# A change to a kernel

A Trainium2 kernel in Tile for eight cores. Each change is traced through the code before it is run; then its result is given, and at the end why.

## The inputs

From the reference program:

~~~python
D_MODEL = 1024
BATCH = 1
SEQ = 512
DEPTH = 2
CHUNK = 64
Q_BLOCK = 128
EPS = 1e-6
SSD_HEAD_DIM = 64
SSD_WIDTH = D_MODEL // 2
SSD_HEADS = SSD_WIDTH // SSD_HEAD_DIM
SSD_GROUPS = 2
SSD_STATE = 64
CONV_WIDTH = 4
XBC_WIDTH = SSD_WIDTH + 2 * SSD_GROUPS * SSD_STATE
POOL_WINDOWS = (2, 4, 8, 16)
POOL_GROUPS = len(POOL_WINDOWS)
POOL_WIDTH = D_MODEL // 4
POOL_GROUP_DIM = POOL_WIDTH // POOL_GROUPS
SB_HEAD_DIM = 64
SB_WIDTH = D_MODEL // 4
SB_HEADS = SB_WIDTH // SB_HEAD_DIM
MIX_WIDTH = SSD_WIDTH + POOL_WIDTH + SB_WIDTH
IN_WIDTH = SSD_WIDTH + XBC_WIDTH + SSD_HEADS + POOL_WIDTH + 3 * SB_WIDTH
PEER_HEADS = 8
PEER_TOPK = 16
N_KEYS = 128
N_EXPERTS = N_KEYS * N_KEYS
PEER_QDIM = 256
PEER_HALF = PEER_QDIM // 2
PEER_BLOCK = 128
kernel_name = "hybrid_ssd_pool_stickbreak_peer"
_drawn_inputs = setup_float32
def setup_float32(seed: int = 0):
    key = jax.random.key(0)
    ks = jax.random.split(key, 22)
    L, D = DEPTH, D_MODEL
    f32 = jnp.float32
    nrm = jax.random.normal
    dt0 = jnp.exp(jax.random.uniform(ks[9], (L, SSD_HEADS), f32,
                                     float(np.log(1e-3)), float(np.log(1e-1))))
    return {
        'x': nrm(ks[0], (BATCH, SEQ, D), f32),
        'c': nrm(ks[1], (BATCH, D), f32),
        'ada_w': nrm(ks[2], (L, D, 6 * D), f32) * (0.5 * D ** -0.5),
        'ada_b': nrm(ks[3], (L, 6 * D), f32) * 0.01,
        'mix_norm_g': 1.0 + 0.05 * nrm(ks[4], (L, D), f32),
        'ffn_norm_g': 1.0 + 0.05 * nrm(ks[5], (L, D), f32),
        'w_in': nrm(ks[6], (L, D, IN_WIDTH), f32) * D ** -0.5,
        'conv_w': nrm(ks[7], (L, CONV_WIDTH, XBC_WIDTH), f32) * CONV_WIDTH ** -0.5,
        'conv_b': nrm(ks[8], (L, XBC_WIDTH), f32) * 0.01,
        'dt_bias': dt0 + jnp.log(-jnp.expm1(-dt0)),
        'a_log': jnp.log(jax.random.uniform(ks[10], (L, SSD_HEADS), f32, 1.0, 16.0)),
        'd_skip': 1.0 + 0.05 * nrm(ks[11], (L, SSD_HEADS), f32),
        'ssd_norm_g': 1.0 + 0.05 * nrm(ks[12], (L, SSD_WIDTH), f32),
        'pool_w': nrm(ks[13], (L, POOL_GROUPS, POOL_GROUP_DIM, POOL_GROUP_DIM), f32) * POOL_GROUP_DIM ** -0.5,
        'pool_scale': 1.0 + 0.1 * nrm(ks[14], (L, POOL_WIDTH), f32),
        'w_out': nrm(ks[15], (L, MIX_WIDTH, D), f32) * MIX_WIDTH ** -0.5,
        'peer_wq': nrm(ks[16], (L, D, PEER_HEADS * PEER_QDIM), f32) * D ** -0.5,
        'peer_keys': nrm(ks[17], (L, PEER_HEADS, 2, N_KEYS, PEER_HALF), f32) * PEER_HALF ** -0.5,
        'peer_u': nrm(ks[18], (L, N_EXPERTS, D), f32) * D ** -0.5,
        'peer_v': nrm(ks[19], (L, N_EXPERTS, D), f32),
        'final_norm_g': 1.0 + 0.05 * nrm(ks[20], (D,), f32),
    }
def setup_float32(seed=0):
    import zlib
    import numpy as np
    out = dict(_drawn_inputs(seed))
    spreads = {}
    factors = {'conv_b': 3.489}
    for name, (base, spread) in spreads.items():
        noise = np.random.default_rng([zlib.crc32(name.encode()), seed]).standard_normal(out[name].shape)
        drawn = base * np.exp(spread * noise) if base else spread * noise
        out[name] = jnp.asarray(drawn.astype(out[name].dtype))
    for name, factor in factors.items():
        out[name] = (out[name] * factor).astype(out[name].dtype)
    return out
def setup_inputs():
    return {k: jnp.asarray(v).astype(jnp.bfloat16) for k, v in setup_float32(0).items()}
~~~

## The kernel

This version passes the check below. Parts that the changes do not touch are left out, as marked.

~~~python
import ml_dtypes
import numpy as np
from concourse import bass, mybir
BF = mybir.dt.bfloat16
F32 = mybir.dt.float32
F16 = mybir.dt.float16
I32 = mybir.dt.int32
AF = mybir.ActivationFunctionType
ALU = mybir.AluOpType
AX = mybir.AxisListType
RG = [list(range(8))]
ALL = ("core_a", "core_b", "hbm")
EPS = 1e-6
NL = 2
WC = 482
# ... lines 16 to 52 left out
def kernel(tc, ins, outs, dbg=None):
    nc = tc.nc
    V, A, P, T, S = nc.vector, nc.scalar, nc.gpsimd, nc.tensor, nc.sync
# ... lines 56 to 71 left out
    with ExitStack() as es:
        es.enter_context(tc.manual_schedule(engines={ET.PE, ET.Activation, ET.DVE, ET.Pool, ET.SP}))
        cp = es.enter_context(tc.sbuf_pool(name="cst", bufs=1))
        wp = es.enter_context(tc.sbuf_pool(name="wts", bufs=1))
        up = es.enter_context(tc.sbuf_pool(name="ust", bufs=6))
        sp = es.enter_context(tc.sbuf_pool(name="act", bufs=1))
        s2 = es.enter_context(tc.sbuf_pool(name="act2", bufs=2))
        pp = es.enter_context(tc.psum_pool(name="ps", bufs=8))
        def bank(shape, dt=F32, name="b"):
            return pp.tile(shape, dt, name=name, tag="b")
        c_col = cp.tile([128, 1], BF, name="c_col")
        S.dma_start(out=c_col[:], in_=ins["c"][:, :].rearrange("o p -> p o"))
        cb = cp.tile([128, 1280], F16, name="cb")
# ... lines 85 to 87 left out
        st2 = cp.tile([96, 128], BF, name="st2")
        A.dma_start(out=st2[:], in_=ins["ada_b"][:, :].rearrange("l (k p) -> (l k) p", p=128))
        st1 = cp.tile([40, 128], BF, name="st1")
        P.dma_start(out=st1[0:16, :], in_=ins["mix_norm_g"][:, :].rearrange("l (k p) -> (l k) p", p=128))
        P.dma_start(out=st1[16:32, :], in_=ins["ffn_norm_g"][:, :].rearrange("l (k p) -> (l k) p", p=128))
        P.dma_start(out=st1[32:40, :], in_=ins["final_norm_g"][:].rearrange("(k p) -> k p", p=128))
# ... lines 94 to 104 left out
        def u_load(l, n=1, g=False):
            for _ in range(n):
                j = nld[l]
                if j >= 16:
                    return
                nld[l] += 1
                un = up.tile([128, 1024], BF, name="un")
                if g:
                    gate(un[0:1, 0:1])
                S.dma_start(out=un[:], in_=ins["peer_u"][l, 128 * j : 128 * j + 128, :])
                ust[l, j] = un
        epst = cp.tile([128, 1], F32, name="epst")
        V.memset(epst[:], EPS)
        ones1 = cp.tile([128, 128], F16, name="ones1")
        V.memset(ones1[:], 1.0)
        cond = cp.tile([128, 1], BF, name="cond")
        A.activation(cond[:], c_col[:], AF.Silu)
        tw = cp.tile([128, 1], F32, name="tw")
        def sqrt_table():
            A.activation(tw[:], epst[:], AF.Sqrt)
        sqrt_table()
        hd = cp.tile([128, 3, NL], BF, name="hd")
        for n, nm in enumerate(("dt_bias", "a_log", "d_skip")):
            A.dma_start(out=hd[:, n, :], in_=ins[nm][:, :].rearrange("l o -> o l").partition_broadcast(128))
        mod = cp.tile([128, NL, 48], F32, name="mod")
        adab = cp.tile([128, 96], F32, name="adab")
        identb = cp.tile([128, 128], BF, name="identb")
        V.tensor_copy(identb[:], cb[:, 0:128])
        def mod_mm(t, cnt, o):
            pm = bank([128, cnt])
            for j in range(cnt):
                T.matmul(pm[:, j : j + 1], lhsT=t[:, o + 128 * j : o + 128 * j + 128], rhs=cond[:], start=True, stop=True)
            sb = cp.tile([128, 48], F32, name="modp")
            V.tensor_copy(sb[:, 0:cnt], pm[:])
            rc = cp.tile([128, 8 * 48], F32, name="modr")
# ... lines 140 to 142 left out
        def mod_fin(rv, dst, bsl, cnt):
            red = cp.tile([128, 48], F32, name="modd")
            V.tensor_reduce(red[:, 0:cnt], rv.rearrange("p r f -> p f r"), axis=AX.X, op=ALU.add)
            V.tensor_add(dst, red[:, 0:cnt], adab[:, bsl])
        rva = mod_mm(ada0, 16, 0)
        pb = bank([128, 96], BF)
        T.transpose(pb[:], st2[:], identb[0:96, 0:96])
        V.tensor_copy(adab[:], pb[:])
        pg = bank([128, 40], BF)
        T.transpose(pg[:], st1[:], identb[0:40, 0:40])
        gv = cp.tile([128, 40], F32, name="gv")
        V.tensor_copy(gv[:], pg[:])
        def gate(t):
            P.memset(t, 0.0)
        cs1 = cp.tile([10, 128], BF, name="cs1")
        cs2 = cp.tile([10, 128], BF, name="cs2")
        V.memset(cs2[:], 0.0)
        cw = ins["conv_w"][:, :, :].rearrange("l k c -> (l k) c")
        cbias = ins["conv_b"]
        S.dma_start(out=cs1[0:8, 0:64], in_=cw[:, bass.ds(pid * 64, 64)])
        S.dma_start(out=cs1[8:10, 0:64], in_=cbias[:, bass.ds(pid * 64, 64)])
        S.dma_start(out=cs1[0:8, 64:128], in_=cw[:, bass.ds((pid // 4) * 64 + 512, 64)])
        S.dma_start(out=cs1[8:10, 64:128], in_=cbias[:, bass.ds((pid // 4) * 64 + 512, 64)])
        S.dma_start(out=cs2[0:8, 64:128], in_=cw[:, bass.ds((pid // 4) * 64 + 640, 64)])
        S.dma_start(out=cs2[8:10, 64:128], in_=cbias[:, bass.ds((pid // 4) * 64 + 640, 64)])
        pband = cp.tile([128, 2, 144], BF, name="pband")
        S.dma_start(out=pband[:], in_=pool_d[bass.ds(pid // 2, 1), :, :].rearrange("o p (k t) -> (o p) k t", k=2))
        cf = cp.tile([128, 256], F32, name="cf")
        psc = cp.tile([128, NL], BF, name="psc")
        pw = cp.tile([64, NL, 32], BF, name="pw")
        st3 = cp.tile([16, 64], BF, name="st3")
        kn = [cp.tile([128, 2, 128], BF, name=f"kn{l}") for l in range(NL)]
# ... lines 175 to 183 left out
        def fill(l, engs):
            for e in engs:
                j = ntr[l]
                if j >= 16:
                    return
                ntr[l] += 1
                un = ust.pop((l, j))
                pu = bank([128, 8, 128], BF)
                for k in range(8):
                    T.transpose(pu[:, k, :], un[:, 128 * k : 128 * k + 128], identb[:])
                dst = UT[:, :, 128 * j : 128 * j + 128]
                if e == "V":
                    V.tensor_copy(dst, pu[:])
                else:
                    A.copy(dst, pu[:])
        vts = [None, None]
        nv = [0, 0]
        def v_alloc(l):
            vts[l] = wp.tile([128, 16, 1024], BF, name=f"vt{l}", tag="vt")
        def v_load(l, n=1):
            if vts[l] is None:
                return
            for _ in range(n):
                j = nv[l]
                if j >= 16:
                    return
                nv[l] += 1
                S.dma_start(out=vts[l][:, j, :], in_=ins["peer_v"][l, 128 * j : 128 * j + 128, :])
        wo = [None, None]
        wq = [None, None]
        def load_wo(l):
            t = wo[l] = wp.tile([128, 8, 1024], BF, name=f"wo{l}", tag="wo")
            gate(t[0:1, 0, 0:1])
# ... lines 217 to 227 left out
        px = bank([128, 8, 64], BF)
        for k in range(8):
            T.transpose(px[:, k, :], x_own[:, 128 * k : 128 * k + 128], identb[0:64, 0:64])
        xT = cp.tile([128, 8, 64], F32, name="xT")
        sq = sp.tile([128, 8, 64], F16, name="sq")
        A.activation(sq[:], px[:], AF.Square)
        V.tensor_copy(xT[:], px[:])
        psn0 = bank([128, 64])
        for k in range(8):
            T.matmul(psn0[:], lhsT=ones1[:], rhs=sq[:, k, :], start=(k == 0), stop=(k == 7))
        def bcn(a, n=8, t=64):
            return a.unsqueeze(2).to_broadcast([128, n, t])
        TS = [slice(0, 32), slice(32, 64), slice(0, 64)]
        def rstd(psn, t=64):
            sd = sp.tile([128, 64], F32, name="sd")
            A.activation(sd[:, 0:t], psn[:], AF.Sqrt, scale=1.0 / 1024, bias=epst[:])
            rs = sp.tile([128, 64], F32, name="rs")
            V.reciprocal(rs[:, 0:t], sd[:, 0:t])
            return rs
        xa = sp.tile([128, 8, 64], F32, name="xa")
        xh = sp.tile([128, 8, 64], F16, name="xh")
        def xa_part(a, m0, m1, h=2):
            t = 64 if h == 2 else 32
            P.tensor_mul(xa[:, m0:m1, TS[h]], xT[:, m0:m1, TS[h]], bcn(a[:, m0:m1], m1 - m0, t))
        sd0 = sp.tile([128, 64], F32, name="sd")
        A.activation(sd0[:], psn0[:], AF.Sqrt, scale=1.0 / 1024, bias=epst[:])
        wl = []
        SEGS = [(0, 64, 512, 1), (64, 64, 1024, 4), (128, 64, 0, 1), (192, 64, 1152, 4), (256, 64, 1544, 2), (320, 64, 1800, 2), (384, 64, 1288, 2), (448, 32, 2056, 1), (480, 1, 1280, 1), (481, 1, 1280, 1)]
        def win_exchange(l, tag, engs):
            r = win_raw[l]
            ws = (sp if tag == "act" else wp).tile([128, 8, WC], BF, name="ws", tag=tag)
            for (o, n, src, rep), e in zip(SEGS, engs):
                if rep == 1:
                    d, s_ = ws[:, :, o : o + n], r[:, src : src + 8 * n].rearrange("p (s n) -> p s n", n=n)
                else:
                    d = ws[:, :, o : o + n].rearrange("p (s b) n -> p s b n", b=rep)
                    s_ = r[:, src : src + (8 // rep) * n].rearrange("p (s n) -> p s n", n=n).unsqueeze(2).to_broadcast([128, 8 // rep, rep, n])
                if e == "V":
                    V.tensor_copy(d, s_)
                elif e == "A":
                    A.copy(d, s_)
                else:
                    P.tensor_copy(d, s_)
            wl.append(wp.tile([128, 8, WC], BF, name=f"wl{l}", tag="wl"))
            a2a(wl[l][:], ws[:], "w")
        win_exchange(0, "act", "VVAAVVPPPP")
        rs0 = sp.tile([128, 64], F32, name="rs")
        V.reciprocal(rs0[:], sd0[:])
        for h, E in enumerate((V, P)):
            E.tensor_mul(xa[:, :, TS[h]], xT[:, :, TS[h]], rs0[:, TS[h]].unsqueeze(1).to_broadcast([128, 8, 32]))
        AB = {}
        def ab(l, w, gcol, shs, scs):
            a = cp.tile([128, 8], F32, name=f"A{l}{w}")
            V.scalar_tensor_tensor(a[:], mod[:, l, scs : scs + 8], 1.0, gv[:, gcol : gcol + 8], op0=ALU.add, op1=ALU.mult)
# ... lines 282 to 284 left out
        hf_cur = [None]
        def hf_dst(h):
            if hf_cur[0] is None:
                hf_cur[0] = sp.tile([128, 2, 8, 256], F16, name="hf")
            return hf_cur[0][:, h].rearrange("p k (r t) -> p k r t", r=8)
        def hk_done():
            t = hf_cur[0]
            hf_cur[0] = None
            return [t[:, :, k, :] for k in range(8)]
        def scale_half(h, l, w, rs, mode=None):
            hb = sp.tile([128, 8, 32], F16, name=f"hb{h}")
            a, sh = AB[l, w]
            E = P if mode == "P" else V
            if mode is None:
                V.tensor_mul(xa[:, :, TS[h]], xa[:, :, TS[h]], rs.unsqueeze(1).to_broadcast([128, 8, 32]))
            else:
                E.tensor_mul(xa[:, :, TS[h]], xa[:, :, TS[h]], bcn(a[:], 8, 32))
            E.tensor_add(hb[:], xa[:, :, TS[h]], bcn(sh, 8, 32))
            return hb
        def norm_half(l, w, psn, h):
            rs = rstd(psn, 32)
            hb = scale_half(h, l, w, rs[:, 0:32])
            coll(hf_dst(h), hb[:], "repeat", "R p k t -> S p k R t")
        def norm_gather(l, w, psn, first=False):
            if first:
                hbs = [scale_half(h, l, w, None, "V") for h in range(2)]
            else:
                rs = rstd(psn)
                hbs = [scale_half(h, l, w, rs[:, TS[h]]) for h in range(2)]
            ds = [hf_dst(h) for h in range(2)]
            with tc.collective(replica_groups=RG, shared_outs=ds, sems=2) as cc:
                incs = [cc.remote_dma_broadcast_einops(ds[h], hbs[h][:], remote_sem=cc.sems[h], repeat="R p k t -> S p k R t") for h in range(2)]
                for h in range(2):
                    cc.wait_inc(cc.sems[h], incs[h], acquire=[ds[h]])
            return hk_done()
        hk = norm_gather(0, 0, None, True)
        gate(cb[0:1, 128:129])
        S.dma_start(out=cb[:, 128:1280], in_=bfc_d[:, 128:1280])
        S.dma_start(out=cf[:], in_=fc_d[:, :])
        S.dma_start(out=psc[64:96, :], in_=ins["pool_scale"][:, :].rearrange("l d -> d l"))
        S.dma_start(out=pw[:], in_=ins["pool_w"][:, 0, :, :].rearrange("l c d -> c l d"))
        S.dma_start(out=st3[:], in_=ins["ssd_norm_g"][:, :].rearrange("l (k p) -> (l k) p", p=64))
        for l in range(NL):
            S.dma_start(out=kn[l][:], in_=ins["peer_keys"][l, 0, :, :, :].rearrange("i k d -> k i d"))
        gate(ada0[0:1, 2048:2049])
        for o in range(2048, 6144, 1024):
            S.dma_start(out=ada0[:, o : o + 1024], in_=ins["ada_w"][0, :, o : o + 1024])
# ... lines 332 to 346 stand in the diff
                for j in range(4):
                    V.tensor_scalar(dg[:, h, j, :], ident, cv[:, h, 4 * l + j : 4 * l + j + 1], None, op0=ALU.mult)
            return dg
        dg0 = mk_dg(0)
        ssg = cp.tile([64, 16], F32, name="ssg")
        hdf = cp.tile([128, 3, NL], F32, name="hdf")
        V.tensor_copy(hdf[:], hd[:])
        aneg = cp.tile([128, NL], F32, name="aneg")
        A.activation(aneg[:], hdf[:, 1, :], AF.Exp)
        V.tensor_scalar_mul(aneg[:], aneg[:], -1.0)
        dsk = cp.tile([64, NL, 64], F16, name="dsk")
        for l in range(NL):
            V.tensor_scalar(dsk[:, l, :], ident[0:64, 0:64], hdf[0:64, 2, l : l + 1], None, op0=ALU.mult)
        pcol = cp.tile([128, NL], F32, name="pcol")
        V.tensor_copy(pcol[64:96, :], psc[64:96, :])
        kT = cp.tile([128, NL, 2, 128], F16, name="kT")
        iota8 = cp.tile([128, 128, 8], F16, name="iota8")
# ... lines 364 to 396 stand in the diff
            dAb, Ed = EA[:, 0].rearrange("p a b -> p (a b)").bitcast(F16).rearrange("p (z a b) -> p z a b", z=2, a=4), EA[:, 1]
# ... lines 398 to 406 stand in the diff
            zs = []
            for i in range(4):
                z = bank([128, wd[i]])
# ... lines 410 to 437 stand in the diff
                for d in range(1, 4):
                    T.matmul(pac[:, d:4], lhsT=triext[:, 128:256], rhs=hl[:, z, 0 : 4 - d], start=False, stop=(z == 1 and d == 3), skip_group_check=True)
            Ac = sp.tile([128, 2, 4], F32, name="Ac")
            V.tensor_copy(Ac[:, 0, :], pac[:])
            V.tensor_scalar_mul(Ac[:, 1, :], pac[:], -1.0)
            pab = bank([128, 512])
            for t in range(4):
                for z in range(2):
                    T.matmul(pab[:, 128 * t : 512], lhsT=dAb[:, z, t, :], rhs=triext[:, 0 : 512 - 128 * t], start=(t == 0 and z == 0), stop=(t == 3 and z == 1), skip_group_check=True)
            for i in range(4):
                V.scalar_tensor_tensor(Ed[:, i, :], pab[:, 128 * i : 128 * i + 128], Ac[:, 0, i : i + 1], ssdmask, op0=ALU.subtract, op1=ALU.min)
            ysend = sp.tile([128, 512], F16, name="ysend")
            for i in range(4):
                z = zs[i]
                T.matmul(z[:, 0:128], lhsT=ident, rhs=maskneg, start=False, stop=False, skip_group_check=True)
# ... lines 453 to 467 stand in the diff
            xdt = sp.tile([128, 4, 64], F16, name="xdt")
            V.tensor_mul(xdt[:], ptr[:], dt[:].unsqueeze(2).to_broadcast([128, 4, 64]))
            for i in range(4):
# ... lines 471 to 485 stand in the diff
                (r_,) = cc.sems
                n = 0
                for h in range(2):
                    n += cc.remote_dma_broadcast_einops(yr[:, :, TS[h]], ysend[:, 256 * h : 256 * h + 256].rearrange("p (s t) -> p s t", s=8), remote_sem=r_, rearrange="R p S t -> S p R t")
# ... lines 490 to 497 stand in the diff
            A.activation(sq[:, m0:m1, TS[h]], xT[:, m0:m1, TS[h]], AF.Square)
            if isinstance(a, tuple):
                xa_part(AB[a][0], m0, m1, h)
            else:
                P.tensor_mul(xh[:, m0:m1, TS[h]], xT[:, m0:m1, TS[h]], bcn(a[:, m0:m1], m1 - m0, 32))
        def ones_mm(psn, m0, m1, h=2):
            for k in range(m0, m1):
                T.matmul(psn[:], lhsT=onesb, rhs=sq[:, k, TS[h]], start=(k == 0), stop=(k == 7), skip_group_check=True)
        def fin_mm(psn, pf, m0, m1, h):
            for k in range(m0, m1):
# ... lines 508 to 515 stand in the diff
            for g in range(2):
                for j in range(4):
                    T.matmul(pn[:, g, :], lhsT=onesb[0:64, 0:64], rhs=ysq[:, 4 * g + j, :], start=(j == 0), stop=(j == 3))
# ... lines 519 to 526 stand in the diff
            for q in range(4):
                pw_ = bank([128, 2, 64])
                for m in range(2):
                    for c in range(8):
                        T.matmul(pw_[:, m, :], lhsT=wo[l][:, c, 256 * q + 128 * m : 256 * q + 128 * m + 128], rhs=yr[:, c, :], start=(c == 0), stop=(c == 7))
                resid(pw_[:], l, 16, 2 * q, 2 * q + 2, a)
                if q > 1:
                    ones_mm(psn, 2 * q - 4, 2 * q - 2)
            ones_mm(psn, 4, 6)
            ones_mm(psn, 6, 8)
            return psn
        RECT = [(0, 1, 16, 0), (1, 2, 8, 16), (2, 4, 5, 24), (4, 8, 3, 34), (8, 16, 1, 46)]
        NCAND = 54
        def ffn(l, hk, vt, a_next, early, vpre, vend):
            qT = sp.tile([128, 2, 512], F16, name="qT", tag="qy")
            pq = [bank([128, 512]), bank([128, 512])]
            for h in range(2):
                hs = slice(256 * h, 256 * h + 256)
                for i in range(2):
                    for k in range(8):
                        T.matmul(pq[i][:, hs], lhsT=wq[l][:, k, 128 * i : 128 * i + 128], rhs=hk[k][:, h, :], start=(k == 0), stop=(k == 7), skip_group_check=True)
            A.copy(qT[:, 0, :], pq[0][:])
            V.tensor_copy(qT[:, 1, :], pq[1][:])
            act = sp.tile([128, 16, 512], F16, name="act")
            up_ = {}
            def U(j, half=None):
                if half != 1:
                    up_[j] = bank([128, 512])
                for k in range(8) if half is None else range(4 * half, 4 * half + 4):
                    T.matmul(up_[j][:].rearrange("p (h c) -> p h c", h=2), lhsT=UT[:, k, 128 * j : 128 * j + 128], rhs=hk[k], start=(k == 0), stop=(k == 7), skip_group_check=True)
                if half != 0:
                    A.activation(act[:, j, :], up_.pop(j)[:], AF.Gelu)
# ... lines 559 to 561 left out
            for h in range(2):
                psc_ = bank([128, 2, 2, 128])
                for t in range(2):
                    for i in range(2):
                        T.matmul(psc_[:, t, i, :], lhsT=qT[:, i, 256 * h + 128 * t : 256 * h + 128 * t + 128], rhs=kT[:, l, i, :], start=True, stop=True)
                V.scalar_tensor_tensor(
# ... lines 568 to 570 left out
                    iota_i.unsqueeze(1).to_broadcast([128, 4, 128]),
# ... lines 572 to 576 left out
            xe = 4 if l == 0 else 5
            for j in range(1, xe):
                U(j)
                early(j)
            for t in range(4):
                scr = [s2.tile([128, 128], F32, name="scr") for _ in range(2)]
# ... lines 583 to 594 left out
            code = sp.tile([128, 4, NCAND], I32, name="code")
            for a0, a1_, nb, o in RECT:
                na = a1_ - a0
                def vw(x, f):
                    return x[:, :, a0:a1_].unsqueeze(3).to_broadcast([128, 4, na, nb]) if f else x[:, :, 0:nb].unsqueeze(2).to_broadcast([128, 4, na, nb])
# ... lines 600 to 604 left out
            V.tensor_sub(cand[:], cand[:], mx[:].unsqueeze(2).to_broadcast([128, 4, NCAND]))
            V.scalar_tensor_tensor(cand[:].bitcast(I32), cand[:].bitcast(I32), -16384, code[:], op0=ALU.bitwise_and, op1=ALU.bitwise_or)
            sel = sp.tile([128, 4, 16], F32, name="sel")
            for t0 in (0, 2):
                scr2 = [s2.tile([128, NCAND], F32, name="scr2") for _ in range(2)]
                for t in range(2):
                    V.max(sel[:, t0 + t, 0:8], cand[:, t0 + t, :])
                for t in range(2):
                    V.match_replace(scr2[t][:], sel[:, t0 + t, 0:8], cand[:, t0 + t, :], -3.0e38)
                for t in range(2):
                    V.max(sel[:, t0 + t, 8:16], scr2[t][:])
            vals = sp.tile([128, 4, 3, 16], F16, name="vals")
            si = sel[:].bitcast(I32)
            ii = sp.tile([128, 4, 2, 16], I32, name="ii")
            ge = sp.tile([128, 4, 16], F32, name="ge")
            A.activation(ge[:], sel[:], AF.Exp)
            V.tensor_scalar(ii[:, :, 0, :], si, 7, 127, op0=ALU.logical_shift_right, op1=ALU.bitwise_and)
            V.tensor_scalar(ii[:, :, 1, :], si, 127, None, op0=ALU.bitwise_and)
            V.tensor_copy(vals[:, :, 0:2, :], ii[:])
            gs = sp.tile([128, 4], F32, name="gs")
            V.tensor_reduce(gs[:], ge[:], axis=AX.X, op=ALU.add)
            V.reciprocal(gs[:], gs[:])
            V.tensor_mul(vals[:, :, 2, :], ge[:], gs[:].unsqueeze(2).to_broadcast([128, 4, 16]))
            U(xe)
            early(xe)
            U(xe + 1, 0)
            pv = bank([48, 4, 128], F16)
            for t in range(4):
                T.transpose(pv[:, t, :], vals[:, t].rearrange("p q e -> p (q e)"), ident)
            U(xe + 1, 1)
            vs = sp.tile([48, 512], F16, name="vs", tag="pooled")
            V.tensor_copy(vs[:], pv[:].rearrange("p t c -> p (t c)"))
            kv = s2.tile([128, 3, 64], F16, name="kv")
            with tc.collective(replica_groups=RG, shared_outs=[kv[:]], sems=1) as cc:
                (r,) = cc.sems
                n = 0
                for q in range(3):
# ... lines 642 to 662 stand in the diff
                    for tt in range(4):
                        t = 4 * h + tt
                        T.matmul(pg_[:, tt, :], lhsT=ob_[:, :, t], rhs=oa[:, :, t], start=True, stop=True)
                    t0 = 8 * (c % 2) + 4 * h
                    A.copy(Gs[:, c // 2, :, :, t0 : t0 + 4].rearrange("p s i t -> p t (s i)"), pg_[:])
                if c % 2:
                    q = c // 2
                    a2a(Gr[:, q].rearrange("p r i t -> p r (i t)"), Gs[:, q].rearrange("p s i t -> p s (i t)"))
                for j in UAFTER[c]:
                    U(j)
            for j in range(14):
                coef(0, j)
            for j in range(16):
                if j >= 14:
                    coef(0, j)
                coef(1, j)
            if dbg:
                dbg(f"kv{l}", kv[:].rearrange("p q t -> p (q t)"))
                dbg(f"coef{l}", act[:, 0, :])
            sqrt_table()
            vpre()
            last = not isinstance(a_next, tuple)
            tick = [0]
            pend = []
            def pump(all_=False):
                while pend and (all_ or pend[0][0] <= tick[0]):
                    pend.pop(0)[1]()
                    if not all_:
                        break
            hst = {}
            def piece(h, m0, m1):
                n = m1 - m0
                hs = slice(256 * h, 256 * h + 256)
                os_ = s2.tile([128, 1024], F16, name="os_")[:, 0 : 256 * n].rearrange("p (s m t) -> p s m t", s=8, m=n)
                orv = s2.tile([128, 1024], F16, name="orv")[:, 0 : 256 * n].rearrange("p (s m t) -> p s m t", s=8, m=n)
                for m in range(m0, m1, 2):
                    pm = bank([128, 2, 256])
                    for mm in range(2):
                        for j in range(16):
                            T.matmul(pm[:, mm, :], lhsT=vt[:, j, 128 * (m + mm) : 128 * (m + mm) + 128], rhs=act[:, j, hs], start=(j == 0), stop=(j == 15), skip_group_check=True)
                        tick[0] += 1
                        if mm == 0:
                            pump()
                    A.copy(os_[:, :, m - m0 : m - m0 + 2, :], pm[:].rearrange("p m (s t) -> p s m t", s=8))
                    if m + 2 < m1:
                        pump()
                a2a(orv.rearrange("p s m t -> p s (m t)"), os_.rearrange("p s m t -> p s (m t)"))
                def red():
                    pr = bank([128, n, 32])
                    for r in range(8):
                        T.matmul(pr[:], lhsT=ident, rhs=orv[:, r, 0:n, :], start=(r == 0), stop=(r == 7))
                    resid(pr[:], l, 40, m0, m1, a_next, h)
                def ones():
                    if m0 == 0:
                        hst[h] = (bank([32, 1]), [bank([32, 4, 128], F16) for _ in range(2)]) if last else (bank([128, 32]),)
                    if last:
                        fin_mm(*hst[h], m0, m1, h)
                    else:
                        ones_mm(hst[h][0], m0, m1, h)
                    if m1 == 8:
                        if last:
                            final_half(h, *hst[h])
                        else:
                            norm_half(*a_next, hst[h][0], h)
                dl = 1 if n == 4 else 0
                pend.append((tick[0] + 1 + dl, red))
                pend.append((tick[0] + 2 + dl, ones))
            for h, m0, m1 in ((0, 0, 4), (0, 4, 8), (1, 0, 4), (1, 4, 6), (1, 6, 8)):
                piece(h, m0, m1)
            while len(pend) > 2:
# ... lines 733 to 738 stand in the diff
            sd = sp.tile([32, 1], F32, name="sdf")
            A.activation(sd[:], psn[:], AF.Sqrt, scale=1.0 / 1024, bias=epst[0:32])
            rs = sp.tile([32, 1], F32, name="rsf")
            V.reciprocal(rs[:], sd[:])
            yo = s2.tile([32, 1024], BF, name="yo", tag="yo")
            V.tensor_scalar(yo[:, 0:512], pf[0][:].rearrange("p k d -> p (k d)"), rs[:], None, op0=ALU.mult)
            A.activation(yo[:, 512:1024], pf[1][:].rearrange("p k d -> p (k d)"), AF.Copy, scale=rs[:])
            fin = wp.tile([32, 2, 8, 512], BF, name=f"fin{h}", tag=("g16", "wo")[h])
            with tc.collective(replica_groups=RG, shared_outs=[fin[:, 0], fin[:, 1]], sems=2) as cc:
                incs = [cc.remote_dma_broadcast_einops(fin[:, q], yo[:, 512 * q : 512 * q + 512], remote_sem=cc.sems[q], repeat="R p f -> S p R f") for q in range(2)]
                for q in range(2):
                    cc.wait_inc(cc.sems[q], incs[q], acquire=[fin[:, q]])
            ov = out[0, 256 * h : 256 * h + 256, :].rearrange("(r p) d -> p r d", p=32)
            for q in range(2):
                (S if q == 0 or h == 0 else A).dma_start(out=ov[:, :, 512 * q : 512 * q + 512], in_=fin[:, q])
        def nop(j=0):
            pass
        rvb, rvc = [], []
        def mid0():
            pass
        def adl1_setup():
            adl1 = wp.tile([128, 8456], BF, name="adl1", tag="g16")
            gate(adl1[0:1, 0:1])
            u_load(0, 3)
            for o in range(0, 6144, 1024):
                S.dma_start(out=adl1[:, o : o + 1024], in_=ins["ada_w"][1, :, o : o + 1024])
            win_raw.append(adl1[:, 6144:8456])
            for o in range(0, 2312, 1156):
# ... lines 767 to 773 stand in the diff
            T.transpose(pg3[:], st3[:], identb[0:16, 0:16])
            V.tensor_copy(ssg[:], pg3[:])
            pk = bank([128, NL, 2, 128], BF)
            for l in range(NL):
                for i in range(2):
# ... lines 779 to 787 stand in the diff
        hk = norm_gather(0, 1, psn)
        v_alloc(0)
        gate(vts[0][0:1, 0, 0:1])
        v_load(0, 1)
        u_load(0, 16)
        v_load(0, 16)
        rvc[0] = mod_mm(rvc[0], 48, 0)
        fill(0, "AVAVA")
        dgl = []
        def early0(j):
            if j == 0:
                win_exchange(1, "wo", "P" * 10)
                load_wq(1)
            if j < 5:
                fill(0, "A")
        def vpre0():
            mod_fin(rvc[0], modf[:, 48:96], slice(48, 96), 48)
            ab(1, 0, 8, 0, 8)
            ab(1, 1, 24, 24, 32)
            dgl.append(mk_dg(1))
            u_load(1, 1, True)
# ... lines 809 to 835 stand in the diff
        hk = norm_gather(1, 1, psn)
        u_load(1, 16)
        fill(1, "AVAV")
        ffn(1, hk, vts[1], gv[:, 32:40], nop, nop, nop)
~~~

## The check

Each version is built for the chip and then run in the instruction-level simulator with its race detector on. The run must end, and the outputs must be finite and agree with the reference within bounds. A version can fail by a data race, a semaphore race, a deadlock, NaN or inf, wrong values, a read of memory that it has not written, or a refusal by the build. The simulator fills memory that was never written with NaN and refuses most reads of bytes that still belong to an earlier tile. Tile gives a tile its slot at its first write; tiles of one tag take their slots in the order in which the code first writes them, while other ready work may be reordered; a deadlock over slots is found when the kernel is built.

## Change 1, to the kernel above

~~~diff
--- before.py
+++ after.py
@@ -332,15 +332,15 @@
         u_load(0, 6)
         load_wo(0)
         load_wq(0)
+        V.tensor_scalar_mul(cs1[:], cs1[:], 0.5)
+        V.tensor_scalar_mul(cs2[:], cs2[:], 0.5)
         pc = bank([128, 2, 10], BF)
         T.transpose(pc[:, 0, :], cs1[:], identb[0:10, 0:10])
         T.transpose(pc[:, 1, :], cs2[:], identb[0:10, 0:10])
         cv = cp.tile([128, 2, 10], F32, name="cv")
         V.tensor_copy(cv[:], pc[:])
         V.memset(cv[0:64, 1, :], 0.0)
-        V.memset(cv[0:64, 1, 3:8:4], 1.0)
-        cvh = cp.tile([128, 2, NL], F32, name="cvh")
-        V.tensor_scalar_mul(cvh[:], cv[:, :, 8:10], 0.5)
+        V.memset(cv[0:64, 1, 3:8:4], 0.5)
         def mk_dg(l):
             dg = cp.tile([128, 2, 4, 128], F16, name="dg", tag="dg")
             for h in range(2):
@@ -364,33 +364,39 @@
         P.tensor_copy(iota8[:], iota_i.unsqueeze(2).to_broadcast([128, 128, 8]))
         rw = cp.tile([128, 2, 515], F16, name="rw")
         P.memset(rw[:, :, 0:3], 0.0)
-        def mixer(l, hk, dg, mid, post):
-            w = wl[l]
+        def pj(l, hk, ps, lo, hi, h):
+            for k in range(8):
+                T.matmul(ps[:, 256 * h : 256 * h + 256], lhsT=wl[l][:, k, lo:hi], rhs=hk[k][:, h, :], start=(k == 0), stop=(k == 7), skip_group_check=True)
+        def tok(l, hk, pt, t):
+            for k in range(8):
+                T.matmul(pt[:, t, :], lhsT=hk[k][:, t // 2, 128 * (t % 2) : 128 * (t % 2) + 128], rhs=wl[l][:, k, 384:481], start=(k == 0), stop=(k == 7), skip_group_check=True)
+        def mixer_a(l, hk, st, part):
+            if part == 0:
+                st += [bank([128, 512]), bank([128, 512])]
+                pj(l, hk, st[0], 256, 384, 0)
+                pj(l, hk, st[1], 0, 128, 0)
+            else:
+                st += [bank([128, 512]), bank([128, 4, 97])]
+                pj(l, hk, st[2], 128, 256, 0)
+                tok(l, hk, st[3], 0)
+                tok(l, hk, st[3], 1)
+            return st
+        def mixer(l, hk, dg, st, post):
             wd = [512 - 128 * i for i in range(4)]
-            def pj(ps, lo, hi, h):
-                for k in range(8):
-                    T.matmul(ps[:, 256 * h : 256 * h + 256], lhsT=w[:, k, lo:hi], rhs=hk[k][:, h, :], start=(k == 0), stop=(k == 7), skip_group_check=True)
-            def tok(pt, t):
-                for k in range(8):
-                    T.matmul(pt[:, t, :], lhsT=hk[k][:, t // 2, 128 * (t % 2) : 128 * (t % 2) + 128], rhs=w[:, k, 384:481], start=(k == 0), stop=(k == 7), skip_group_check=True)
-            psq, p1, p2 = bank([128, 512]), bank([128, 512]), bank([128, 512])
-            pt = bank([128, 4, 97])
-            pj(psq, 256, 384, 0)
-            pj(p1, 0, 128, 0)
-            pj(p2, 128, 256, 0)
-            tok(pt, 0)
-            tok(pt, 1)
-            pj(psq, 256, 384, 1)
+            psq, p1, p2, pt = st
+            pj(l, hk, psq, 256, 384, 1)
             qs = sp.tile([64, 512], F16, name="qs")
             ks = sp.tile([64, 512], F16, name="ks")
             V.tensor_scalar_mul(qs[:], psq[0:64, :], 0.125)
             A.copy(ks[:], psq[64:128, :])
-            tok(pt, 2)
-            tok(pt, 3)
+            pj(l, hk, p1, 0, 128, 1)
+            V.tensor_copy(rw[:, 0, 3:515], p1[:])
+            pj(l, hk, p2, 128, 256, 1)
+            V.tensor_copy(rw[:, 1, 3:515], p2[:])
+            tok(l, hk, pt, 2)
+            tok(l, hk, pt, 3)
             dt = sp.tile([128, 4], F32, name="dt")
             A.activation(dt[:], pt[:, :, 96], AF.Softplus, bias=hdf[:, 0, l : l + 1])
-            xpv = sp.tile([128, 4, 96], F16, name="xpv")
-            V.tensor_copy(xpv[:], pt[:, :, 0:96])
             dA = sp.tile([128, 4], F32, name="dA")
             V.tensor_scalar_mul(dA[:], dt[:], aneg[:, l : l + 1])
             EA = sp.tile([128, 2, 4, 128], F32, name="EA", tag="t4")
@@ -398,9 +404,8 @@
             hl = sp.tile([128, 2, 4], F16, name="hl")
             V.tensor_copy(hl[:, 0, :], dA[:])
             V.tensor_sub(hl[:, 1, :], dA[:], hl[:, 0, :])
-            P.tensor_copy(dAb, hl[:].unsqueeze(3).to_broadcast([128, 2, 4, 128]))
-            pj(p1, 0, 128, 1)
-            V.tensor_copy(rw[:, 0, 3:515], p1[:])
+            xpv = sp.tile([128, 4, 96], F16, name="xpv")
+            V.tensor_copy(xpv[:], pt[:, :, 0:96])
             SW = sp.tile([128, 4, 4, 512], F16, name="SW", tag="act")
             SPt, W = SW[:, 0], SW[:, 1]
             D, M = SW[:, 2], SW[:, 3]
@@ -410,28 +415,20 @@
                 T.matmul(z[:], lhsT=ks[:, 128 * i : 128 * i + 128], rhs=qs[:, 128 * i : 512], start=True, stop=False, skip_group_check=True)
                 A.activation(SPt[:, i, 0 : wd[i]], z[:], AF.Softplus)
                 zs.append(z)
-            pj(p2, 128, 256, 1)
-            V.tensor_copy(rw[:, 1, 3:515], p2[:])
+            P.tensor_copy(dAb, hl[:].unsqueeze(3).to_broadcast([128, 2, 4, 128]))
             P.tensor_mul(SPt[:, :, 0:128], SPt[:, :, 0:128], mask01.unsqueeze(1).to_broadcast([128, 4, 128]))
             acts = []
             for h in range(2):
                 pcv = bank([128, 512])
+                T.matmul(pcv[:], lhsT=(cs1, cs2)[h][:], rhs=identb[0:10, 8 + l : 9 + l].to_broadcast([10, 512]), start=True, stop=False, skip_group_check=True)
                 for kk in range(4):
-                    T.matmul(pcv[:], lhsT=dg[:, h, kk, :], rhs=rw[:, h, kk : kk + 512], start=(kk == 0), stop=(kk == 3))
+                    T.matmul(pcv[:], lhsT=dg[:, h, kk, :], rhs=rw[:, h, kk : kk + 512], start=False, stop=(kk == 3), skip_group_check=True)
                 a = sp.tile([128, 512], F16, name=f"a{h}")
                 th = s2.tile([128, 512], F32, name="th", tag="os_")
-                xb = s2.tile([128, 512], F32, name="xb", tag="orv")
-                A.activation(th[:], pcv[:], AF.Tanh, scale=0.5, bias=cvh[:, h, l : l + 1])
-                A.activation(xb[:], pcv[:], AF.Identity, scale=0.5, bias=cvh[:, h, l : l + 1])
-                V.scalar_tensor_tensor(a[:], th[:], 1.0, xb[:], op0=ALU.add, op1=ALU.mult)
+                A.activation(th[:], pcv[:], AF.Tanh)
+                V.scalar_tensor_tensor(a[:], th[:], 1.0, pcv[:], op0=ALU.add, op1=ALU.mult)
                 acts.append(a)
             a1, a2 = acts
-            pp1 = bank([64, 512])
-            for t in range(4):
-                wt = min(144, 512 - 128 * t)
-                T.matmul(pp1[:, 128 * t : 128 * t + wt], lhsT=xpv[:, t, 0:64], rhs=pband[:, min(t, 1), 0:wt], start=(t == 0), stop=(t == 3), skip_group_check=True)
-            pooled = sp.tile([64, 512], F16, name="pooled")
-            A.copy(pooled[:], pp1[:])
             pac = bank([128, 4])
             for z in range(2):
                 T.matmul(pac[:], lhsT=triext[:, 0:128], rhs=hl[:, z, :], start=(z == 0), stop=False, skip_group_check=True)
@@ -453,15 +450,13 @@
                 T.matmul(z[:], lhsT=negtri, rhs=SPt[:, i, 0 : wd[i]], start=False, stop=(i == 3), skip_group_check=True)
                 for j in range(i + 1, 4):
                     T.matmul(z[:, 128 * (j - i) :], lhsT=negones, rhs=SPt[:, j, 0 : wd[j]], start=False, stop=(j == 3), skip_group_check=True)
+                if i < 2:
+                    A.activation(W[:, i, 0 : wd[i]], z[:], AF.Exp)
             A.activation(D[:, :, 0:128], Ed, AF.Exp)
             for i in range(3):
-                if i < 3:
-                    A.activation(D[:, i, 128 : wd[i]], pab[:, 128 * (i + 1) : 512], AF.Exp, bias=Ac[:, 1, i : i + 1])
-            for i in range(4):
+                A.activation(D[:, i, 128 : wd[i]], pab[:, 128 * (i + 1) : 512], AF.Exp, bias=Ac[:, 1, i : i + 1])
+            for i in range(2, 4):
                 A.activation(W[:, i, 0 : wd[i]], zs[i][:], AF.Exp)
-            pmx = bank([128, 512])
-            T.matmul(pmx[64:96, :], lhsT=pw[:, l, :], rhs=pooled[:], start=True, stop=True, tile_position=(0, 64))
-            A.activation(ysend[64:96, :], pmx[64:96, :], AF.Copy, scale=pcol[64:96, l : l + 1])
             ptr = bank([128, 4, 64], F16)
             for i in range(4):
                 T.transpose(ptr[:, i, :], a1[0:64, 128 * i : 128 * i + 128], ident[0:64, 0:64])
@@ -471,15 +466,24 @@
                 pcb = bank([128, wd[i]])
                 T.matmul(pcb[:], lhsT=a1[64:128, 128 * i : 128 * i + 128], rhs=a2[64:128, 128 * i : 512], start=True, stop=True)
                 V.tensor_mul(M[:, i, 0 : wd[i]], pcb[:], D[:, i, 0 : wd[i]])
+            pp1 = bank([64, 512])
+            for t in range(4):
+                wt = min(144, 512 - 128 * t)
+                T.matmul(pp1[:, 128 * t : 128 * t + wt], lhsT=xpv[:, t, 0:64], rhs=pband[:, min(t, 1), 0:wt], start=(t == 0), stop=(t == 3), skip_group_check=True)
+            pooled = sp.tile([64, 512], F16, name="pooled")
+            A.copy(pooled[:], pp1[:])
+            po = bank([128, 512])
+            for i in range(4):
+                T.matmul(po[96:128, 128 * i : 512], lhsT=xpv[:, i, 64:96], rhs=W[:, i, 0 : wd[i]], start=(i == 0), stop=(i == 3), tile_position=(0, 96), skip_group_check=True)
+            A.copy(ysend[96:128, :], po[96:128, :])
+            pmx = bank([128, 512])
+            T.matmul(pmx[64:96, :], lhsT=pw[:, l, :], rhs=pooled[:], start=True, stop=True, tile_position=(0, 64))
+            A.activation(ysend[64:96, :], pmx[64:96, :], AF.Copy, scale=pcol[64:96, l : l + 1])
             py = bank([64, 512])
             T.matmul(py[:], lhsT=dsk[:, l, :], rhs=a1[0:64, :], start=True, stop=False, skip_group_check=True)
             for i in range(4):
                 T.matmul(py[:, 128 * i : 512], lhsT=xdt[:, i, :], rhs=M[:, i, 0 : wd[i]], start=False, stop=(i == 3), skip_group_check=True)
             V.tensor_mul(ysend[0:64, :], py[:], a2[0:64, :])
-            po = bank([128, 512])
-            for i in range(4):
-                T.matmul(po[96:128, 128 * i : 512], lhsT=xpv[:, i, 64:96], rhs=W[:, i, 0 : wd[i]], start=(i == 0), stop=(i == 3), tile_position=(0, 96), skip_group_check=True)
-            A.copy(ysend[96:128, :], po[96:128, :])
             sqrt_table()
             yr = s2.tile([128, 8, 64], F16, name="yr")
             with tc.collective(replica_groups=RG, shared_outs=[yr[:]], sems=1) as cc:
@@ -490,8 +494,9 @@
                 cc.wait_inc(r_, n, acquire=[yr[:]])
             if dbg:
                 dbg(f"ysend{l}", ysend[:])
-            post()
-            return yr
+            ysq = sp.tile([64, 8, 64], F16, name="ysq")
+            post(lambda: V.tensor_mul(ysq[:], yr[0:64], yr[0:64]))
+            return yr, ysq
         def resid(ps, l, gs, m0, m1, a, h=2):
             for m in range(m0, m1):
                 V.scalar_tensor_tensor(xT[:, m, TS[h]], ps[:, m - m0, :], mod[:, l, gs + m : gs + m + 1], xT[:, m, TS[h]], op0=ALU.mult, op1=ALU.add)
@@ -508,8 +513,7 @@
                 T.transpose(pf[k // 4][:, k % 4, :], xh[:, k, TS[h]], ident)
                 T.matmul(psn[:], lhsT=sq[:, k, TS[h]], rhs=onesb[:, 0:1], start=(k == 0), stop=(k == 7), skip_group_check=True)
         def mix_out(l, yr, mid, a):
-            ysq = sp.tile([64, 8, 64], F16, name="ysq")
-            V.tensor_mul(ysq[:], yr[0:64], yr[0:64])
+            yr, ysq = yr
             yg = sp.tile([64, 8, 64], F32, name="yg", tag="yg")
             P.tensor_mul(yg[:], yr[0:64], ssg[:, 8 * l : 8 * l + 8].unsqueeze(2).to_broadcast([64, 8, 64]))
             pn = bank([64, 2, 64])
@@ -519,8 +523,8 @@
             sg = sp.tile([64, 2, 64], F32, name="sg")
             A.activation(sg[:], pn[:], AF.Sqrt, scale=1.0 / 256, bias=epst[0:64])
             rg = sp.tile([64, 2, 64], F32, name="rg")
-            V.reciprocal(rg[:], sg[:])
             for g in range(2):
+                V.reciprocal(rg[:, g], sg[:, g])
                 V.tensor_mul(yr[0:64, 4 * g : 4 * g + 4], yg[:, 4 * g : 4 * g + 4], rg[:, g, :].unsqueeze(1).to_broadcast([64, 4, 64]))
             mid()
             psn = bank([128, 64])
@@ -642,21 +646,21 @@
                     for h in range(2):
                         n += cc.remote_dma_broadcast_einops(kv[:, q, TS[h]], vs[16 * q : 16 * q + 16, 256 * h : 256 * h + 256], remote_sem=r, rearrange="R e (S t) -> S (R e) t")
                 cc.wait_inc(r, n, acquire=[kv[:]])
-            for j in range(xe + 2, xe + 5):
+            for j in range(xe + 2, min(xe + 5, 9)):
                 U(j)
             Gs = wp.tile([128, 4, 8, 16, 16], F16, name="Gs", tag="wo")
             Gr = wp.tile([128, 4, 8, 16, 16], F16, name="Gr", tag="g16")
             def coef(q, j):
                 av = act[:, j, 256 * q : 256 * q + 256].rearrange("p (r c t) -> p c r t", r=8, c=2)
                 V.tensor_mul(av, av, Gr[:, 2 * q : 2 * q + 2, :, j, :])
-            UAFTER = {0: (9,), 1: (), 2: (10,), 3: (), 4: (11,), 5: (12,), 6: (13,), 7: (14, 15)} if l == 0 else {0: (10,), 1: (), 2: (11,), 3: (), 4: (12,), 5: (), 6: (13,), 7: (14, 15)}
+            UAFTER = {0: (9,), 1: (), 2: (10,), 3: (11,), 4: (), 5: (12,), 6: (13,), 7: (14, 15)} if l == 0 else {0: (9,), 1: (10,), 2: (), 3: (11,), 4: (12,), 5: (), 6: (13,), 7: (14, 15)}
             for c in range(8):
                 oa = s2.tile([128, 128, 8], F16, name="oa", tag="os_")
                 ob_ = s2.tile([128, 128, 8], F16, name="obh", tag="orv")
                 def kb(q):
                     return kv[:, q, 8 * c : 8 * c + 8].unsqueeze(1).to_broadcast([128, 128, 8])
                 V.tensor_tensor(oa[:], iota8[:], kb(0), op=ALU.is_equal)
-                (P if c in (3, 5) else V).tensor_mul(oa[:], oa[:], kb(2))
+                (P if c in () else V).tensor_mul(oa[:], oa[:], kb(2))
                 V.tensor_tensor(ob_[:], iota8[:], kb(1), op=ALU.is_equal)
                 for h in range(2):
                     pg_ = bank([128, 4, 128])
@@ -733,6 +737,7 @@
                 pump(False) if pend[0][0] <= tick[0] else pend.pop(0)[1]()
             vend()
             pend.pop(0)[1]()
+            vend()
             pend.pop(0)[1]()
             vend()
         def final_half(h, psn, pf):
@@ -767,7 +772,7 @@
                 S.dma_start(out=win_raw[1][:, o : o + 1156], in_=ins["w_in"][1, :, o : o + 1156])
             u_load(0, 3)
             rvc.append(adl1)
-        def post0():
+        def post0(ysq_):
             rvb.append(mod_mm(ada0, 32, 2048))
             adl1_setup()
             pg3 = bank([64, 16], BF)
@@ -779,9 +784,12 @@
                     T.transpose(pk[:, l, i, :], kn[l][:, i, :], identb[:])
             A.copy(kT[:], pk[:])
             fill(0, "AVA")
+            ysq_()
             mod_fin(rvb[0], modf[:, 16:48], slice(16, 48), 32)
             ab(0, 1, 16, 24, 32)
-        yr = mixer(0, hk, dg0, mid0, post0)
+        st = mixer_a(0, hk, [], 0)
+        mixer_a(0, hk, st, 1)
+        yr = mixer(0, hk, dg0, st, post0)
         psn = mix_out(0, yr, lambda: fill(0, "AAA"), (0, 1))
         if dbg:
             dbg("xm0", xT[:].rearrange("p k t -> p (k t)"))
@@ -809,27 +817,36 @@
             u_load(1, 5)
             load_wo(1)
         vn = [0]
+        st1m, hkA = [], []
         def vend0():
             if vn[0] == 0:
                 v_alloc(1)
-                fill(1, "AVA")
+                fill(1, "AV")
+                hf = hf_cur[0]
+                hkA.extend(hf[:, :, k, :] for k in range(8))
+                mixer_a(1, hkA, st1m, 0)
+            elif vn[0] == 1:
+                fill(1, "V")
             else:
-                fill(1, "A")
+                fill(1, "AAA")
+                mixer_a(1, hkA, st1m, 1)
             vn[0] += 1
         ffn(0, hk, vts[0], (1, 0), early0, vpre0, vend0)
         if dbg:
             dbg("xT1", xT[:].rearrange("p k t -> p (k t)"))
         hk = hk_done()
         gate(vts[1][0:1, 0, 0:1])
+        v_load(1, 1)
         u_load(1, 4)
-        v_load(1, 11)
-        def post1():
-            gate(vts[1][0:1, nv[1], 0:1])
-            v_load(1, 1)
-            u_load(1, 3)
-            v_load(1, 4)
-            fill(1, "AVAVA")
-        yr = mixer(1, hk, dgl[0], nop, post1)
+        v_load(1, 8)
+        def post1(ysq_):
+            u_load(1, 1, True)
+            u_load(1, 2)
+            v_load(1, 2)
+            fill(1, "VA")
+            ysq_()
+            fill(1, "A")
+        yr = mixer(1, hk, dgl[0], st1m, post1)
         psn = mix_out(1, yr, lambda: fill(1, "AAA"), (1, 1))
         if dbg:
             dbg("xm1", xT[:].rearrange("p k t -> p (k t)"))
~~~

### Trace

1. The hunks, in order.
 - Hunk 1 (332): halves `cs1` and `cs2` in place; the gate tap becomes 0.5; `cvh` goes.
 - Hunk 2 (364): `pj` and `tok` are lifted out; `mixer_a` fills four banks early (parts 0 and 1); the `mixer` order changes.
 - Hunks 3 and 4 (398, 410): `dAb` and `xpv` move; the conv bias becomes a matmul; `xb` goes; the pool matmul moves.
 - Hunks 5 and 6 (453, 471): `W[0:2]` exponentials come earlier; `pp1`, `po` and `pmx` move after the `M` products.
 - Hunks 7, 8 and 9 (490, 508, 519): `ysq` moves into `post`; the reciprocal is split by group.
 - Hunk 10 (642): the schedule of `U` changes; all `oa` products go to the Vector engine.
 - Hunk 11 (733): a third `vend()`.
 - Hunks 12 and 13 (767, 779): `post0` takes a callback; `mixer_a` is called for layer 0.
 - Hunk 14 (809): `vend0` in three stages; new counts of `u_load` and `v_load` for layer 1; `post1` rewritten.

2. Conv arithmetic. Is the bias still right? `cs1` rows 0:8 and 8:10 are written by DMA over columns 0:64 and 64:128, and `cs2` is zeroed first, so both multiplies read written bytes. The bias matmul has K=10, `lhsT=cs1[:]` and `rhs=identb[0:10, 8 + l : 9 + l]` repeated 512 times, so each column receives row 8+l, the halved bias. `dg` is built from the halved `cv`, so `pcv` holds x/2, and `(tanh(x/2)+1)*x/2` is SiLU. For the gate half, bias row columns 0:64 are zero and tap 3 (indices 3 and 7) is 0.5, which gives SiLU of z too. `start=True` is on the bias matmul alone and covers all 512 columns. `V.scalar_tensor_tensor` now takes `th` from SBUF and `pcv` from PSUM; the Trainium skill's PSUM page allows one PSUM tensor input to a VectorE instruction. Halving bf16 is exact. This closes.

3. When does `mixer_a` run for layer 1, and has `hf` half 0 arrived? Ticks in `ffn`: piece 0 ends at tick 4 and pends red 6, ones 7. Piece 1 ends at 8, having run those two, and pends 10 and 11. In piece 2 the pump at tick 11 runs `ones` for h=0, m1=8, hence `norm_half(1,0,...,0)`. Piece 2 pends 14, 15; piece 3 pends 15, 16; piece 4 runs red2 at tick 15 and pends 17, 18. The while loop runs ones2, red3 and ones3. Then come vend 0, red4, vend 1, ones4 (which sends half 1) and vend 2. So `hf_cur[0]` is set at vend 0, and parts 0 and 1 read only `hk[k][:, 0, :]`, that is `hf[:, 0]`, while half 1 lands in `hf[:, 1]`. `wl[1]` comes from `win_exchange(1, ...)` in `early0`, earlier. No cross-core cycle follows: all that part 0 waits for was sent before it.

4. PSUM banks. At vend 0 the live ones are `hst[1]` (1), one fill bank and two of `st`; at vend 2 there are four of `st` plus a fill. In `mixer`, `psq`, `p1`, `p2` and `pt` are emptied by `qs`/`ks`, two `rw` copies and `dt`/`xpv`. In layer 0, even if slots were taken strictly in turn, z0..z3 would take the other four, `pcv`, `pcv`, `pac`, `pab` would take the `st` slots, and `ptr`, `pcb0..2` the z slots, which wait for the four `W` exponentials. Those stand ahead of `ptr` on ScalarE and need only earlier work. `start=True` in the second half clears bits of the finished first half but not its data; nothing accumulates there later. This closes.

5. Moved work in `mixer`. `xpv` is written before `pp1` and `po`; `W[:, 0:2]` and `W[:, 2:4]` are both exponentiated before `po`; `pooled` precedes `pmx`. `dAb` is written by Pool before the `pab` matmuls read it. `EA` gets its first write there, and `Ed` is written after. `ysend` rows 0:64, 64:96 and 96:128 are all written before the broadcast. `post` runs `ysq_()` before `mix_out` reads `ysq`. Closed.

6. The `U` schedule. Layer 0: `range(6, 9)` as before, then 9, 10, 11, 12, 13, 14, 15. Layer 1: xe=5 gives `range(7, 9)`, then 9 to 15. Each index once.

7. `peer_u` for layer 1. Loads: `u_load(1, 1, True)` and `u_load(1, 5)` make 0..5. Fills in vend: "AV", "V", "AAA" take 0..5. `u_load(1, 4)` makes 6..9; `post1` loads 10 and 11, 12; fills "VA", "A" take 6, 7, 8; `mix_out` "AAA" takes 9..11; `u_load(1, 16)` loads 13..15; "AVAV" takes 12..15. With six slots, tile 12 waits for fill of tile 6, whose load is ahead of it on the sync queue. No cycle, and the total is 16.

8. `peer_v` for layer 1. Does the count reach 16? `v_alloc(1)` makes a new tile of tag "vt" in a pool with `bufs=1`, so it takes the slot of layer 0's tile. The old lines: `v_load(1, 11)`, `v_load(1, 1)`, `v_load(1, 4)`, exactly 16. The new lines: `v_load(1, 1)` loads j=0; `v_load(1, 8)` loads 1..8; `post1`'s `v_load(1, 2)` loads 9 and 10. `nv[1]` ends at 11.

9. Does a later line load 11..15? After the hunk come `hk = norm_gather(1, 1, psn)`, `u_load(1, 16)`, `fill(1, "AVAV")` and `ffn(1, hk, vts[1], gv[:, 32:40], nop, nop, nop)`. None is a `v_load`; the callbacks are `nop`. Layer 0 does have its `v_load(0, 16)`, but that names `vts[0]`. The left-out lines inside `ffn` cannot be checked; the old printed counts needed no load from them.

10. Who reads them? `piece` issues `lhsT=vt[:, j, ...]` for `j in range(16)`, so the first piece of layer 1 reads `vt[:, 11]` through `vt[:, 15]`. In this tile nothing has written those bytes: the gate wrote one element of j=0, and the DMAs wrote 0..10. The 5 * 2048 = 10240 bytes per partition still hold layer 0's `peer_v`. That is a read of an earlier tile's data, refused by the simulator.

11. Remaining places. The split reciprocal writes `rg[:, g]` before its use. `c in ()` sends all `oa` products to the Vector engine, which is legal. The third `vend` is a `nop` in layer 1.

12. Forecast: steps 2 to 7 show no race or cycle, and the certain fault is the five missing `peer_v` blocks, met in the first value matmuls of layer 1's `piece`. The values would also be wrong, but the read of bytes that the new `vt` tile never wrote comes first. The remaining doubt is a load hidden in a left-out line.

Verdict before the run: it reads memory that it has not written, or goes out of bounds (chance of passing: 5 in 100).

### Result

The version read memory that it had not written, or went out of bounds.

~~~text
concourse.bass_interp.WorkerFailure: Worker process crashed during simulation: 1 (exit code 1), 2 (exit code 1), 3 (exit code 1), 4 (exit code 1), 5 (exit code 1), 6 (exit code 1), 7 (exit code 1), 8 (exit code 1)
Worker 1 raised RuntimeError: Attempt to read data for sbuf tensor vt1_1958 (id: 182) accessed memory that's potentially conflicting with
- vt0_834 (line 202, id: 101)
(The other workers' errors are in this exception's `raised`, and on stderr.)
~~~

## Trying a fix

Steps 8 to 10 found it: `vt1_1958` is layer 1's `peer_v` tile, and `vt0_834` from line 202 the earlier tile under its unwritten blocks 11..15. A repair must load these before `piece` reads them; the tail, as layer 0 does, leaves the counts in `post1` alone.

~~~diff
--- before.py
+++ after.py
@@ -853,4 +853,5 @@
         hk = norm_gather(1, 1, psn)
         u_load(1, 16)
+        v_load(1, 16)
         fill(1, "AVAV")
         ffn(1, hk, vts[1], gv[:, 32:40], nop, nop, nop)
~~~

`v_load(1, 16)` starts at `nv[1]` = 11 and stops at 16, so `piece` reads only written blocks. It needs no new space. On the sync queue it follows `peer_u` tiles 13 to 15, whose slots are freed by the fills of tiles 7 to 9, already issued, so no cycle arises. What remains is a fault behind the first, such as a race on the early `hf` reads or wrong values in layer 1; that risk is small. Chance of passing: 88 in 100.

The patched version passed the check.

The run confirms that the five missing loads were the fault and that no second one in the change fails the check; the patched version was not run on a chip. `v_load(1, 16)` cures the fault. It takes back no line of the change, but the loads of blocks 11 to 15 now stand after `norm_gather(1, 1, psn)` in the code. No run tested a hunk alone.

## Why change 1 failed

The deciding rule is the check's: most reads of bytes that still belong to an earlier tile are refused, and this one was. Before the change, counts that added up to `range(16)` protected the value matmuls. That a matmul of `piece` is the refused reader is likely, since the message names no instruction. A chip would be harmed too: by the code, the matmuls would take layer 0's values for those five blocks.

The trace in hindsight. The forecast was right, and steps 8 to 10 decided it. The results settle step 9's doubt: no left-out line loaded the missing blocks. The patch leaves the order of step 3 and the fills of step 7 as they were, and the patched version passed.

To carry over. When a change re-splits a counted load over several call sites, add up the counts up to the first full read and compare with the reader's loop bound; here 11 loads stood against `range(16)`, in a slot that a previous layer's tile had filled.
